# A change to a kernel

A Trainium2 kernel in Tile. Each change is traced through the code before it is run; then its result is given, and at the end why.

## The reference

~~~python
import jax, jax.numpy as jnp
from jax import lax
import numpy as np
D_MODEL = 1024
BATCH = 1
SEQ = 1024
DEPTH = 1
DEC_BATCH = 8
DEC_SEQ = 8
PAST_LEN = 8192
PAGE_SIZE = 128
D_MIX = D_MODEL
D_A = D_MIX // 2
A_HEADS = 8
A_HEAD_DIM = D_A // A_HEADS
CHUNK = 128
D_B = D_MIX // 4
CONV_B = 31
D_C = D_MIX - D_A - D_B
CONV_C = 3
D_IN = 2 * D_A + 2 * D_B + 3 * D_C
D_FF = 4 * D_MODEL
EPS = 1e-6
kernel_name = "hybrid_chunkmlp_conformerconv_shortconv_step"
def rmsnorm(x, g):
    xf = x.astype(jnp.float32)
    y = xf * lax.rsqrt(jnp.mean(xf * xf, axis=-1, keepdims=True) + EPS)
    return (y * g.astype(jnp.float32)).astype(x.dtype)
def layernorm(x, g, b):
    xf = x.astype(jnp.float32)
    mu = jnp.mean(xf, axis=-1, keepdims=True)
    var = jnp.mean(jnp.square(xf - mu), axis=-1, keepdims=True)
    y = (xf - mu) * lax.rsqrt(var + EPS)
    return (y * g.astype(jnp.float32) + b.astype(jnp.float32)).astype(x.dtype)
def causal_dwconv(xpad, w):
    return lax.conv_general_dilated(
        xpad, w[:, None, :].astype(xpad.dtype), window_strides=(1,), padding='VALID',
        dimension_numbers=('NWC', 'WIO', 'NWC'), feature_group_count=xpad.shape[-1])
def spatial_prompt(v, ws_tril, bias):
    n, t, _ = v.shape
    vc = v.reshape(n, t // CHUNK, CHUNK, A_HEADS, A_HEAD_DIM)
    mix = jnp.einsum('hts,ncshd->ncthd', ws_tril, vc) + bias.T[None, None, :, :, None]
    return mix.reshape(n, t, D_A)
def spatial_sample(v, ws_tril, bias):
    n, t, _ = v.shape
    p0 = PAST_LEN % CHUNK
    w = ws_tril[:, p0:p0 + t, p0:p0 + t]
    bb = bias[:, p0:p0 + t]
    vh = v.reshape(n, t, A_HEADS, A_HEAD_DIM)
    mix = jnp.einsum('hts,nshd->nthd', w, vh) + bb.T[None, :, :, None]
    return mix.reshape(n, t, D_A)
def mixer_block(h, hist_b, hist_c, spatial_fn, w_in, a_ln_g, a_ln_b, ws_tril, a_bias,
                b_conv_w, b_conv_b, b_ln_g, b_ln_b, c_conv_w, w_out):
    z = h @ w_in
    s = np.cumsum([D_A, D_A, D_B, D_B, D_C, D_C])
    za_u, za_v, zb_a, zb_g, zc_b, zc_c, zc_x = jnp.split(z, list(s), axis=-1)
    u = jax.nn.gelu(za_u)
    v = layernorm(jax.nn.gelu(za_v), a_ln_g, a_ln_b)
    ya = u * spatial_fn(v, ws_tril, a_bias)
    glu = zb_a * jax.nn.sigmoid(zb_g)
    xb = jnp.concatenate([hist_b, glu], axis=1)
    yb = causal_dwconv(xb, b_conv_w) + b_conv_b
    yb = jax.nn.silu(layernorm(yb, b_ln_g, b_ln_b))
    cx = zc_c * zc_x
    xc = jnp.concatenate([hist_c, cx], axis=1)
    yc = zc_b * causal_dwconv(xc, c_conv_w)
    y = jnp.concatenate([ya, yb, yc], axis=-1) @ w_out
    return (y, xb[:, xb.shape[1] - (CONV_B - 1):], xc[:, xc.shape[1] - (CONV_C - 1):], v)
def setup_inputs(seed: int = 0) -> dict:
    key = jax.random.key(seed)
    ks = jax.random.split(key, 24)
    nrm = lambda k, shp, sc: jax.random.normal(k, shp, jnp.float32) * sc
    return {
        "x_prompt": nrm(ks[0], (BATCH, SEQ, D_MODEL), 1.0),
        "x_sample": nrm(ks[1], (DEC_BATCH, DEC_SEQ, D_MODEL), 1.0),
        "state_conv_b": nrm(ks[2], (DEPTH, DEC_BATCH, CONV_B - 1, D_B), 0.5),
        "state_conv_c": nrm(ks[3], (DEPTH, DEC_BATCH, CONV_C - 1, D_C), 0.5),
        "norm1_g": 1.0 + nrm(ks[4], (DEPTH, D_MODEL), 0.02),
        "w_in": nrm(ks[5], (DEPTH, D_MODEL, D_IN), D_MODEL ** -0.5),
        "a_ln_g": 1.0 + nrm(ks[6], (DEPTH, D_A), 0.02),
        "a_ln_b": nrm(ks[7], (DEPTH, D_A), 0.02),
        "a_ws": nrm(ks[8], (DEPTH, A_HEADS, CHUNK, CHUNK), CHUNK ** -0.5),
        "a_bias": 1.0 + nrm(ks[9], (DEPTH, A_HEADS, CHUNK), 0.02),
        "b_conv_w": nrm(ks[10], (DEPTH, CONV_B, D_B), CONV_B ** -0.5),
        "b_conv_b": nrm(ks[11], (DEPTH, D_B), 0.02),
        "b_ln_g": 1.0 + nrm(ks[12], (DEPTH, D_B), 0.02),
        "b_ln_b": nrm(ks[13], (DEPTH, D_B), 0.02),
        "c_conv_w": nrm(ks[14], (DEPTH, CONV_C, D_C), CONV_C ** -0.5),
        "w_out": nrm(ks[15], (DEPTH, D_MIX, D_MODEL), D_MIX ** -0.5),
        "norm2_g": 1.0 + nrm(ks[16], (DEPTH, D_MODEL), 0.02),
        "w_ff1": nrm(ks[17], (DEPTH, D_MODEL, D_FF), D_MODEL ** -0.5),
        "w_ff2": nrm(ks[18], (DEPTH, D_FF, D_MODEL), D_FF ** -0.5),
        "norm_f_g": 1.0 + nrm(ks[19], (D_MODEL,), 0.02),
    }
def reference(x_prompt, x_sample, state_conv_b, state_conv_c, norm1_g, w_in, a_ln_g, a_ln_b,
              a_ws, a_bias, b_conv_w, b_conv_b, b_ln_g, b_ln_b, c_conv_w, w_out, norm2_g,
              w_ff1, w_ff2, norm_f_g):
    xp, xs = x_prompt, x_sample
    cb_p, cc_p, cb_s, cc_s, v_s = [], [], [], [], []
    for l in range(DEPTH):
        ws_tril = jnp.tril(a_ws[l])
        lw = (w_in[l], a_ln_g[l], a_ln_b[l], ws_tril, a_bias[l], b_conv_w[l], b_conv_b[l],
              b_ln_g[l], b_ln_b[l], c_conv_w[l], w_out[l])
        hp = rmsnorm(xp, norm1_g[l])
        zb = jnp.zeros((xp.shape[0], CONV_B - 1, D_B), xp.dtype)
        zc = jnp.zeros((xp.shape[0], CONV_C - 1, D_C), xp.dtype)
        yp, nbp, ncp, _ = mixer_block(hp, zb, zc, spatial_prompt, *lw)
        xp = xp + yp
        hp = rmsnorm(xp, norm2_g[l])
        xp = xp + jnp.square(jax.nn.relu(hp @ w_ff1[l])) @ w_ff2[l]
        hs = rmsnorm(xs, norm1_g[l])
        ys, nbs, ncs, vs = mixer_block(hs, state_conv_b[l], state_conv_c[l], spatial_sample, *lw)
        xs = xs + ys
        hs = rmsnorm(xs, norm2_g[l])
        xs = xs + jnp.square(jax.nn.relu(hs @ w_ff1[l])) @ w_ff2[l]
        cb_p.append(nbp); cc_p.append(ncp); cb_s.append(nbs); cc_s.append(ncs); v_s.append(vs)
    y_prompt = rmsnorm(xp, norm_f_g)
    y_sample = rmsnorm(xs, norm_f_g)
    new_conv_b_prompt = jnp.stack(cb_p)
    new_conv_c_prompt = jnp.stack(cc_p)
    new_conv_b_sample = jnp.stack(cb_s)
    new_conv_c_sample = jnp.stack(cc_s)
    new_chunk_v_sample = jnp.stack(v_s)
    return (y_prompt, y_sample, new_conv_b_prompt, new_conv_c_prompt, new_conv_b_sample, new_conv_c_sample, new_chunk_v_sample)
_first_inputs = setup_inputs
def setup_inputs(seed=0):
    import zlib
    import numpy as np
    out = dict(_first_inputs(seed))
    spreads = {}
    factors = {'a_ln_g': 2.731,
     'a_ln_b': 2.848,
     'a_bias': 7.147,
     'b_conv_b': 5.24,
     'b_ln_g': 8.0,
     'b_ln_b': 8.0,
     'norm2_g': 3.51,
     'norm_f_g': 2.854}
    for name, (base, spread) in spreads.items():
        noise = np.random.default_rng([zlib.crc32(name.encode()), seed]).standard_normal(out[name].shape)
        drawn = base * np.exp(spread * noise) if base else spread * noise
        out[name] = __import__('jax').numpy.asarray(drawn.astype(out[name].dtype))
    for name, factor in factors.items():
        out[name] = (out[name] * factor).astype(out[name].dtype)
    return out
_narrow_inputs = setup_inputs
def setup_inputs(seed=0):
    out = dict(_narrow_inputs(seed))
    wider = {'state_conv_c': 3.03,
     'a_ln_g': 3.07,
     'a_ln_b': 3.07,
     'a_bias': 3.92,
     'b_ln_g': 4.7,
     'b_ln_b': 4.11,
     'norm_f_g': 3.24}
    for name, times in wider.items():
        mean = out[name].mean()
        out[name] = (mean + times * (out[name] - mean)).astype(out[name].dtype)
    return out
_drawn_inputs = setup_inputs
def setup_inputs(seed=0):
    import zlib
    import numpy as np
    out = dict(_drawn_inputs(seed))
    spreads = {}
    factors = {}
    for name, (base, spread) in spreads.items():
        noise = np.random.default_rng([zlib.crc32(name.encode()), seed]).standard_normal(out[name].shape)
        drawn = base * np.exp(spread * noise) if base else spread * noise
        out[name] = __import__('jax').numpy.asarray(drawn.astype(out[name].dtype))
    for name, factor in factors.items():
        out[name] = (out[name] * factor).astype(out[name].dtype)
    return out
~~~

## The kernel

This version passes the check below. Parts that the changes do not touch are left out, as marked.

~~~python
from collections import deque
from contextlib import ExitStack
import concourse.bass as bass
import concourse.tile as tile
from concourse import mybir
from concourse._compat import with_exitstack
F32 = mybir.dt.float32
F32R = mybir.dt.float32r
AF = mybir.ActivationFunctionType
ALU = mybir.AluOpType
AX = mybir.AxisListType
P = 128
NT = 1088
NPR = 1024
CH = [(0, 384), (384, 384), (768, 320)]
KT = 8
# ... lines 17 to 22 stand in the diff
NSEQ = 8
TS = 8
GW = NCB + NPR + NSEQ * (NCB + TS)
XW = NCC + NPR + NSEQ * (NCC + TS)
C_G1, C_G2, C_GF, C_CB, C_LG, C_LB, C_WB, C_WC, C_AB = 0, 8, 16, 24, 26, 28, 30, 92, 98
NPAR = 102
@with_exitstack
def tile_trunk_step(ctx: ExitStack, tc: tile.TileContext, x, w, par, wst, wss, abias, lng, lnb, stb, stc,
                    y, nbp, ncp, nbs, ncs, nvs):
    nc = tc.nc
# ... lines 33 to 46 stand in the diff
    def f(ap):
        return ap.bitcast(F32)
    xr_dram = x.rearrange("(k p) t -> p k t", p=P)
    y_dram = y.rearrange("(k p) t -> p k t", p=P)
    parT = pool.tile([P, NPAR], F32, tag="par", name="parT")
    sp.dma_start(out=parT, in_=par)
    pexp = pool.tile([P, 13], F32, tag="pexp", name="pexp")
    means = pool.tile([P, 2], F32R, tag="means", name="means")
    mean1k = means[:, 0:1].to_broadcast([P, P])
    mean1k_f, mean256_f = (f(means[:, i:i + 1]).to_broadcast([P, P]) for i in range(2))
    rcmp = pool.tile([P, 34], F32, tag="rcmp", name="rcmp")
    rcol = pool.tile([P, 9], F32, tag="rcol", name="rcol")
    def pc(c, i):
        return parT[:, c + i:c + i + 1]
    def halves(a, hi, lo, lo_eng):
        act.activation(out=hi, in_=a, func=AF.Copy)
        lo_eng.tensor_tensor(out=lo, in0=a, in1=f(hi), op=ALU.subtract)
        return hi, lo
    def mean_rows(col, parts):
        n = parts[0].shape[1]
        st = bank()[:, :n]
        for i, a in enumerate(parts):
            pe.matmul(st, col, a, start=i == 0, stop=i == len(parts) - 1)
        return st
    def rstd_half(col, parts, tok, temp=scratch, how=None):
        n = tok[1]
        st = mean_rows(col, parts)
        sc = temp(F32, n)
        dve.transpose(out=sc, in_=st)
        return (how or rstd_pow)(tok, sc)
    def rstd_newton(tok, sc):
        t0, n = tok
        v = sc.rearrange("p (b j) -> p j b", j=32)
        m, r = v[:, 1], v[:, 2]
        y0 = rcmp[:, t0 // 32:(t0 + n) // 32]
        dve.tensor_scalar(out=m, in0=v[:, 0], scalar1=EPS, scalar2=None, op0=ALU.add)
        act.activation(out=r, in_=m, func=AF.Sqrt)
        dve.reciprocal(out=y0, in_=r)
        dve.tensor_tensor(out=r, in0=y0, in1=y0, op=ALU.mult)
        dve.scalar_tensor_tensor(out=r, in0=r, scalar=-0.5, in1=m, op0=ALU.mult, op1=ALU.mult)
        dve.scalar_tensor_tensor(out=y0, in0=r, scalar=1.5, in1=y0, op0=ALU.add, op1=ALU.mult)
    def rstd_pow(tok, sc):
        t0, n = tok
        b0, nb = t0 // 32, n // 32
        rc = rcmp[:, b0:b0 + nb]
        gp.tensor_scalar(out=rc, in0=sc[:, :n].rearrange("p (b j) -> p b j", j=32)[:, :, 0],
                         scalar1=EPS, scalar2=None, op0=ALU.add)
        gp.tensor_tensor(out=rc, in0=rc, in1=pexp[:, :nb], op=ALU.pow)
    def rstd_bcast(tok, out):
        t0, n = tok
        b0, nb = t0 // 32, n // 32
        dve.transpose(out=out.rearrange("p (b j) -> p b j", j=32),
                      in_=rcmp[:, b0:b0 + nb].unsqueeze(2).to_broadcast([P, nb, 32]))
    raws = {}
# ... lines 101 to 107 stand in the diff
        lo = ring.tile([P, 1024], F32R, tag="lo", name=nm("wlo")) if lo_t is None else lo_t
# ... lines 109 to 119 stand in the diff
    xl = [pool.tile([P, NT], F32R, tag=f"al{k}", name=f"xl{k}") for k in range(KT)]
    mix = pool.tile([P, 4, NT], F32, tag="cm", name="mix")
    rb = pool.tile([P, NT], F32, tag="rb", name="rb")
    XR = KT * CM
    bufA = pool.tile([P, 4352], F32, tag="cn", name="bufA")
    bufB = pool.tile([P, 4352], F32, tag="yh", name="bufB")
    bufV = pool.tile([P, 4352], F32R, tag="yl", name="bufV")
    wsS = pool.tile([P, 1088], F32R, tag="v", name="wsS")
    xraw = [bufA[:, :XR].rearrange("p (k t) -> p k t", k=KT), bufB[:, :XR].rearrange("p (k t) -> p k t", k=KT)]
    xraw.append(xraw[0])
# ... lines 130 to 137 left out
    gp.memset(f(ones_r), 1.0)
    gp.memset(f(means[:, 0:1]), 1.0 / 1024)
    gp.memset(f(means[:, 1:2]), 1.0 / 256)
    gp.memset(pexp, -0.5)
    wvh = [pool.tile([P, 1024], F32R, tag=f"yth{i}", name=f"wvh{i}") for i in range(4)]
    wvl = [pool.tile([P, 1024], F32R, tag=f"ytl{i}", name=f"wvl{i}") for i in range(4)]
    def x_load(c, k0, k1):
        t0, n = CH[c]
        sp.dma_start(out=xraw[c][:, k0:k1, :n], in_=xr_dram[:, k0:k1, t0:t0 + n])
    def x_split(c, k):
        t0, n = CH[c]
        src = xraw[c][:, k, :n]
        act.activation(out=xh[k][:, t0:t0 + n], in_=src, func=AF.Copy, scale=pc(C_G1, k))
        dve.scalar_tensor_tensor(out=xl[k][:, t0:t0 + n], in0=src, scalar=pc(C_G1, k),
                                 in1=f(xh[k][:, t0:t0 + n]), op0=ALU.mult, op1=ALU.subtract)
    def x_sq(c, k):
        n = CH[c][1]
        act.activation(out=xraw[c][:, k:k + 2, :n], in_=xraw[c][:, k:k + 2, :n], func=AF.Square)
    def x_sum(c):
        t0, n = CH[c]
        v = xraw[c]
        if c < 2:
            dve.tensor_reduce(out=rb[:, t0:t0 + n], in_=v[:, :, :n].rearrange("p k t -> p t k"), op=ALU.add, axis=AX.X)
            return
        return [lambda a=a, o=o: gp.tensor_tensor(out=o, in0=v[:, 0:a, :n] if a > 1 else v[:, 0, :n],
                                                  in1=v[:, a:2 * a, :n] if a > 1 else v[:, 1, :n], op=ALU.add)
                for a, o in ((4, v[:, 0:4, :n]), (2, v[:, 0:2, :n]), (1, rb[:, t0:t0 + n]))]
    def x_half(c):
        t0, n = CH[c]
# ... lines 167 to 171 left out
    def x_rcol(c):
        t0 = CH[c][0]
        xpow.pop(c)()
        i0, b0 = 3 * c, t0 // 32
# ... lines 176 to 191 left out
    def v_tile(i, mid=None, at=6):
# ... lines 193 to 202 left out
        gp.tensor_scalar(out=t[:, 1:2], in0=t[:, 7:8], scalar1=EPS, scalar2=None, op0=ALU.add)
        gp.tensor_tensor(out=t[:, 1:2], in0=t[:, 1:2], in1=pexp[:, 0:1], op=ALU.pow)
# ... lines 205 to 214 left out
    def v_mix(i):
# ... lines 216 to 229 left out
        else:
            ps = bank()
            wsv = [wsS[64:128, 512 * m:512 * m + 512].rearrange("p (h t) -> p h t", h=8) for m in range(2)]
# ... lines 233 to 247 left out
    for kp in range(4):
        if kp == 0:
            raws[0] = ring.tile([P, 1024], F32, tag="raw", name="wv0")
# ... lines 251 to 258 left out
    wsr = ring.tile([P, 1024], F32, tag="raw", name="wsr")
    sp.dma_start(out=wsr, in_=wst)
    wsr2 = ring.tile([P, 1024], F32, tag="raw", name="wsr2")
    sp.dma_start(out=wsr2[64:128, :512], in_=wss)
    sp.dma_start(out=lngT, in_=lng.partition_broadcast(P))
    raw = raws.pop(0)
# ... lines 265 to 267 left out
        (dve if k else gp).tensor_tensor(out=wvl[0][:, s], in0=raw[:, s], in1=f(wvh[0][:, s]), op=ALU.subtract)
# ... lines 269 to 304 left out
        sp.dma_start(out=abT[64 * h:64 * h + 64], in_=abias[h].partition_broadcast(64))
    sp.dma_start(out=lnbT[64:128], in_=lnb.partition_broadcast(64))
    wv3 = wsr.rearrange("p (h t) -> p h t", h=8)
    gp.affine_select(out=wv3, in_=wv3, pattern=[[0, 8], [1, P]], channel_multiplier=-1, base=0,
                     compare_op=ALU.is_ge, fill=0.0)
    ws3 = wsr2[64:128, :512].rearrange("p (h t) -> p h t", h=8)
    gp.affine_select(out=ws3, in_=ws3, pattern=[[0, 8], [1, 64]], channel_multiplier=-1, base=0,
                     compare_op=ALU.is_ge, fill=0.0)
    act.activation(out=bufV[:, 2048:3072], in_=wsr, func=AF.Copy)
    gp.tensor_tensor(out=bufV[:, 3072:4096], in0=wsr, in1=f(bufV[:, 2048:3072]), op=ALU.subtract)
# ... lines 315 to 318 left out
    gp.tensor_tensor(out=wsS[64:128, 512:1024], in0=wsr2[64:128, :512], in1=f(wsS[64:128, 0:512]), op=ALU.subtract)
# ... lines 320 to 328 left out
    for m in range(2):
        ps = bank()
        pe.matmul(ps, ones_r, bufV[:, 2048 + 512 * m:2560 + 512 * m], start=True, stop=False)
        pe.matmul(ps, ones_r, bufV[:, 3072 + 512 * m:3584 + 512 * m], start=False, stop=True)
        for j in range(2):
            for h in range(2):
                q = slice(64 * h, 64 * h + 64)
                a = abT[q, 2 * m + j]
                dve.scalar_tensor_tensor(out=a, in0=ps[q, P * (2 * j + h):P * (2 * j + h) + P],
                                         scalar=parT[q, C_AB + 2 * m + j:C_AB + 2 * m + j + 1], in1=a,
                                         op0=ALU.mult, op1=ALU.add)
# ... lines 340 to 348 left out
    split(4, dve)
    load(6)
# ... lines 351 to 366 left out
    for c in range(3):
        rstd_bcast(CH[c], rb[:, CH[c][0]:sum(CH[c])])
    bg = deque()
    credit = [0.0]
    def pop(n):
        credit[0] += n
        while credit[0] >= 1:
            credit[0] -= 1
            if bg:
                bg.popleft()()
            if bgs:
                bgs.popleft()()
# ... lines 379 to 387 stand in the diff
        nxt[0] += 1
        if now:
            ahead(j)
        body(wts.pop(j))
    def wsl(wt, k):
        return hl(wt, slice(P * k, P * k + P))
    def xs(c, k):
        t0, n = CH[c]
        return xh[k][:, t0:t0 + n], xl[k][:, t0:t0 + n]
    def in_job(evac, extra=None, npop=0):
        def body(wt):
            for c in range(3):
                t0, n = CH[c]
                ps = bank()
                for k in range(KT):
                    mm3(ps[:, :n], wsl(wt, k), xs(c, k), k == 0, k == KT - 1)
                if extra:
                    extra(c)
                evac(c, ps[:, :n], slice(t0, t0 + n), n)
                pop(npop)
        job(body)
# ... lines 409 to 413 left out
    bgs = deque()
    def g_sl(ft, c):
        t0, n = CH[c]
        m = min(n, NPR - t0)
        out = [(slice(0, m), glu[:, ft, NCB + t0:NCB + t0 + m])]
        if t0 + n > NPR:
            out.append((slice(m, n), glu[:, ft, NCB + NPR:].rearrange("p (n t) -> p n t", n=NSEQ)[:, :, NCB:]))
        return out
    def x_sl(cx, ft, c):
        t0, n = CH[c]
        m = min(n, NPR - t0)
        out = [(slice(0, m), cx[:, ft, NCC + t0:NCC + t0 + m])]
        if t0 + n > NPR:
            out.append((slice(m, n), cx[:, ft, NCC + NPR:].rearrange("p (n t) -> p n t", n=NSEQ)[:, :, NCC:]))
# ... lines 428 to 430 left out
    def conv31(ft):
# ... lines 432 to 434 left out
        def tap(j):
            w, src, d = pc(C_WB, 31 * ft + j), glu[:, ft, j:j + NPR], dst[:, :NPR]
# ... lines 437 to 440 left out
        def tap_s(j):
            w, src = pc(C_WB, 31 * ft + j), smp[:, :, j:j + TS]
# ... lines 443 to 461 left out
    def g_evac(ft):
        def ev(c, ps, s, n):
            sc = scratch()
# ... lines 465 to 474 left out
    ya = [None, None]
    yb = [None, None]
    yc = [None, None]
    def u_evac(ut):
        def ev(c, ps, s, n):
            sc = scratch()
# ... lines 481 to 510 left out
        sp.dma_start(out=seq, in_=buf[:, :, NPR:NPR + hist])
# ... lines 512 to 514 left out
    ya[0] = pool.tile([P, 4, NT], F32R, tag="yh", name="yah")
    ya[1] = pool.tile([P, 4, NT], F32R, tag="yl", name="yal")
# ... lines 517 to 529 left out
        sp.dma_start(out=cx[:, ft, NCC + NPR:].rearrange("p (n t) -> p n t", n=NSEQ)[:, :, :NCC], in_=stcd[:, ft])
    yc[0] = [pool.tile([P, NT], F32R, tag=f"yth{2 + i}", name=f"ych{i}") for i in range(2)]
    yc[1] = [pool.tile([P, NT], F32R, tag=f"ytl{2 + i}", name=f"ycl{i}") for i in range(2)]
    def c_evac(ft):
        def ev(c, ps, s, n):
            sc = scratch()
# ... lines 536 to 554 left out
    def b_evac(ft):
        def ev(c, ps, s, n):
            sc = scratch()
# ... lines 558 to 564 left out
    def ln_steps(c):
        t0, n = CH[c]
        s = slice(t0, t0 + n)
        def a():
            gp.tensor_tensor(out=lnm[:, :n], in0=accs[0][:, s], in1=accs[1][:, s], op=ALU.add)
        def b():
            st = mean_rows(mean256_f, [lnm[:, :n]])
            q = [lnq[:, :n], scratch(F32, n)]
            for ft in range(2):
                dve.tensor_tensor(out=accs[ft][:, s], in0=accs[ft][:, s], in1=st, op=ALU.subtract)
                act.activation(out=q[ft], in_=accs[ft][:, s], func=AF.Square)
            dve.tensor_tensor(out=q[0], in0=q[0], in1=q[1], op=ALU.add)
        def d():
            rstd_half(mean256_f, [lnq[:, :n]], CH[c])
        def e():
            bc = scratch()
            rstd_bcast(CH[c], bc[:, :n])
            for ft in range(2):
                dve.tensor_tensor(out=accs[ft][:, s], in0=accs[ft][:, s], in1=bc[:, :n], op=ALU.mult)
                act.activation(out=accs[ft][:, s], in_=accs[ft][:, s], func=AF.Silu, scale=pc(C_LG, ft),
                               bias=pc(C_LB, ft))
        def g():
            for ft in range(2):
                act.activation(out=yb[0][ft][:, s], in_=accs[ft][:, s], func=AF.Copy)
                dve.tensor_tensor(out=yb[1][ft][:, s], in0=accs[ft][:, s], in1=f(yb[0][ft][:, s]), op=ALU.subtract)
# ... lines 590 to 592 left out
    ln_slots = [[(ln_at.index(k - 2 * c), c) for c in range(3) if k - 2 * c in ln_at] for k in range(10)]
    def ln_slot():
        if ln_slots:
            for i, c in ln_slots.pop(0):
                ln[c][i]()
    for ft in range(2):
        if ft:
            lo_of[0] = dve
            pop(len(bg) + 1)
            credit[0] = 0.0
            bg.extend([lambda: None] * PAD + [ln_slot] * 10)
        rate = 1 if ft else RATE
        in_job(c_evac(ft), npop=rate)
        in_job(cx_evac(ft), npop=rate)
        if ft:
            tails(cx, NCC, ncpd, ncsd)
# ... lines 609 to 618 stand in the diff
        for k in range(4):
# ... lines 620 to 655 stand in the diff
    load(nxt[0] + 3)
# ... lines 657 to 800 stand in the diff
    import numpy as np
    c = np.ascontiguousarray
    x = np.concatenate([i["x_prompt"].reshape(1024, 1024), i["x_sample"].reshape(64, 1024)], 0)
    w_in = i["w_in"][0]
    def cols(m):
        k, n = m.shape
        t = m.reshape(8, 128, n // 128, 128)
        return [t[:, :, j].transpose(1, 0, 2).reshape(128, 1024) for j in range(n // 128)]
    ws = []
    wv = w_in[:, 512:1024].reshape(4, 2, 128, 512)
    ws += [wv[j].transpose(1, 0, 2).reshape(128, 1024) for j in range(4)]
    u, a, g = cols(w_in[:, :512]), cols(w_in[:, 1024:1280]), cols(w_in[:, 1280:1536])
    b, cc, xx = cols(w_in[:, 1536:1792]), cols(w_in[:, 1792:2048]), cols(w_in[:, 2048:2304])
# ... lines 814 to 823 stand in the diff
           pp(i["b_ln_b"][0])]
    for m in (i["b_conv_w"][0], i["c_conv_w"][0]):
        par += [m[:, :128].T, m[:, 128:].T]
    par.append(pp(i["a_ln_b"][0]))
    a_ws = i["a_ws"][0]
    wss = np.zeros((8, 8, 8, 8, 8), np.float32)
    for n in range(8):
        wss[n, :, :, n] = a_ws[:, :8, :8].transpose(2, 0, 1)
    return {
        "x": c(x.T), "w": c(np.stack(ws)), "par": c(np.concatenate(par, 1)),
        "wst": c(a_ws.transpose(2, 0, 1).reshape(128, 1024)), "wss": c(wss.reshape(64, 512)),
        "abias": c(i["a_bias"][0].reshape(4, 2, 128).transpose(1, 0, 2)),
# ... lines 836 to 838 left out
def _unlayout(r):
    y = r["y"].T
    return (y[:1024].reshape(1, 1024, 1024), y[1024:].reshape(8, 8, 1024), r["nbp"].T[None, None],
            r["ncp"].T[None, None], r["nbs"].transpose(1, 2, 0)[None], r["ncs"].transpose(1, 2, 0)[None],
            r["nvs"].reshape(1, 8, 8, 512))
def kernel(**inputs):
# ... lines 845 to 849 left out
    for name, a in _layout({k: np.asarray(v) for k, v in inputs.items()}).items():
        arrays[f"in_{name}"] = a
        args.append(nc.dram_tensor(f"in_{name}", a.shape, mybir.dt.from_np(a.dtype), kind="ExternalInput").ap())
    for name, shape in _OUTS:
        args.append(nc.dram_tensor(f"out_{name}", shape, F32, kind="ExternalOutput").ap())
# ... lines 855 to 857 left out
    return _unlayout({name: r.results[0][f"out_{name}"] for name, _ in _OUTS})
~~~

## The check

Each version is built for the chip and then run in the instruction-level simulator with its race detector on. The run must end, and the outputs must be finite and agree with the reference within bounds. A version can fail by a data race, a semaphore race, a deadlock, NaN or inf, wrong values, a read of memory that it has not written, or a refusal by the build. The simulator fills memory that was never written with NaN and refuses most reads of bytes that still belong to an earlier tile. Tile gives a tile its slot at its first write; tiles of one tag take their slots in the order in which the code first writes them, while other ready work may be reordered; a deadlock over slots is found when the kernel is built.

## Change 1, to the kernel above

~~~diff
--- before.py
+++ after.py
@@ -17,6 +17,9 @@
 CM = 384
 EPS = 1e-6
 RATE = 2.4
+SEQ = list(range(26)) + list(range(18, 26))
+H = 272
+G2 = 2 * H
 PAD = 3
 NCB = 30
 NCC = 2
@@ -33,14 +36,26 @@
     pool = ctx.enter_context(tc.tile_pool(name="main", bufs=1))
     ring = ctx.enter_context(tc.tile_pool(name="ring", bufs=2))
     scr = ctx.enter_context(tc.tile_pool(name="scr", bufs=3))
-    psum = ctx.enter_context(tc.tile_pool(name="psum", bufs=8, space=bass.MemoryType.PSUM))
+    first = ctx.enter_context(ExitStack())
+    psum = first.enter_context(tc.tile_pool(name="psum", bufs=8, space=bass.MemoryType.PSUM))
+    dram = ctx.enter_context(tc.tile_pool(name="dram", bufs=1, space=bass.MemoryType.DRAM))
     ctx.enter_context(tc.manual_schedule())
     act, dve, gp, pe, sp = nc.scalar, nc.vector, nc.gpsimd, nc.tensor, nc.sync
     cnt = [0]
     def nm(s):
         cnt[0] += 1
         return f"{s}_{cnt[0]}"
+    pairs = []
+    def pair(i):
+        return pairs[0].tile([P, 1024], F32, tag=f"pp{i % 4}", name=nm("pp"))
+    turn = [0]
+    at_bank = []
+    def new_pair():
+        turn[0] += 1
+        return pair(turn[0])
     def bank():
+        if pairs:
+            return (pair(at_bank.pop(0)) if at_bank else new_pair())[:, :512]
         return psum.tile([P, 512], F32, tag="mm", name=nm("mm"))
     def scratch(dt=F32, n=CM):
         return scr.tile([P, CM], dt, tag="scr", name=nm("scr"))[:, :n]
@@ -101,7 +116,7 @@
     wts = {}
     def load(i, tag="raw"):
         raws[i] = ring.tile([P, 1024], F32, tag=tag, name=nm("raw"))
-        sp.dma_start(out=raws[i], in_=w[i])
+        sp.dma_start(out=raws[i], in_=w[SEQ[i]])
     def split(i, lo_eng, hi_t=None, lo_t=None):
         raw = raws.pop(i)
         hi = ring.tile([P, 1024], F32R, tag="hi", name=nm("whi")) if hi_t is None else hi_t
@@ -109,11 +124,11 @@
         act.activation(out=hi, in_=raw, func=AF.Copy)
         lo_eng.tensor_tensor(out=lo, in0=raw, in1=f(hi), op=ALU.subtract)
         wts[i] = (hi, lo)
-    def mm3(ps, a, b, first, last):
+    def mm3(ps, a, b, first, last, chain=False):
         (ah, al), (bh, bl) = a, b
-        pe.matmul(ps, ah, bh, start=first, stop=False)
-        pe.matmul(ps, ah, bl, start=False, stop=False)
-        pe.matmul(ps, al, bh, start=False, stop=last)
+        pe.matmul(ps, ah, bh, start=first, stop=False, skip_group_check=chain)
+        pe.matmul(ps, ah, bl, start=False, stop=False, skip_group_check=chain)
+        pe.matmul(ps, al, bh, start=False, stop=last, skip_group_check=chain)
     def hl(t, s):
         return t[0][:, s], t[1][:, s]
     xh = [pool.tile([P, NT], F32R, tag=f"ah{k}", name=f"xh{k}") for k in range(KT)]
@@ -379,9 +394,9 @@
     nxt = [4]
     lo_of = [gp]
     def ahead(j):
-        if j + 1 < 90:
+        if j + 1 < len(SEQ):
             split(j + 1, lo_of[0])
-        if j + 3 < 90:
+        if j + 3 < len(SEQ):
             load(j + 3)
     def job(body, now=True):
         j = nxt[0]
@@ -609,10 +624,11 @@
         in_job(b_evac(ft), npop=rate)
     ysrc = [((ya[0][:, k], ya[1][:, k])) for k in range(4)] + \
            [(yb[0][i], yb[1][i]) for i in range(2)] + [(yc[0][i], yc[1][i]) for i in range(2)]
-    wo2 = [pool.tile([P, 1024], F32R, tag=f"a{m}7", name=f"wo2{m}") for m in "hl"]
-    x2h = [pool.tile([P, NT], F32R, tag=f"ah{k}", name=f"x2h{k}") for k in range(KT - 1)]
-    x2l = [pool.tile([P, NT], F32R, tag=f"al{k}", name=f"x2l{k}") for k in range(KT - 1)]
+    wo2 = [pool.tile([P, NT], F32R, tag=f"a{m}7", name=f"wo2{m}")[:, :1024] for m in "hl"]
     rb2 = pool.tile([P, NT], F32, tag="rb", name="rb2")
+    first.close()
+    pairs.append(ctx.enter_context(tc.tile_pool(name="pairs", bufs=1, space=bass.MemoryType.PSUM)))
+    x2d = dram.tile([KT, P, NT], F32, tag="x2d", name="x2d")
     x2 = []
     def x2_load(tag):
         t = pool.tile([P, 4, NT], F32, tag=tag, name=f"x2_{tag}")
@@ -620,36 +636,85 @@
             a = (4 * len(x2) + k) * P
             sp.dma_start(out=t[:, k], in_=x[a:a + P, :])
         x2.append(t)
-    def out_evac(fo, c, ps):
-        t0, n = CH[c]
-        s = slice(t0, t0 + n)
+    def gs(g):
+        return slice(G2 * g, G2 * g + G2)
+    def both(ps, gr=(0, 1)):
+        return ps.rearrange("p (g t) -> p g t", g=2)[:, gr[0]:gr[-1] + 1, :H]
+    def halfs(a, gr=(0, 1)):
+        return a.rearrange("p (g t) -> p g t", g=2)[:, gr[0]:gr[-1] + 1]
+    def out_part(ps, wt, g, ks, first, last):
+        for h in range(2):
+            t0 = G2 * g + H * h
+            for k in ks:
+                mm3(ps[:, 512 * h:512 * h + H], wsl(wt, k), hl(ysrc[k], slice(t0, t0 + H)),
+                    first and k == ks[0], last and k == ks[-1])
+    def out_evac(fo, g, ps):
+        s = gs(g)
         xx = x2[fo // 4][:, fo % 4, s]
-        dve.tensor_tensor(out=xx, in0=ps, in1=xx, op=ALU.add)
-        act.activation(out=x2h[fo][:, s], in_=xx, func=AF.Copy, scale=pc(C_G2, fo))
-        dve.scalar_tensor_tensor(out=x2l[fo][:, s], in0=xx, scalar=pc(C_G2, fo), in1=f(x2h[fo][:, s]),
-                                 op0=ALU.mult, op1=ALU.subtract)
-        sc = rb2[:, s] if fo == 0 else scratch()[:, :n]
-        gp.tensor_tensor(out=sc, in0=xx, in1=xx, op=ALU.mult)
+        dve.tensor_tensor(out=halfs(xx), in0=both(ps), in1=halfs(xx), op=ALU.add)
+        sc = rb2[:, s] if fo == 0 else vv[0][:, G2 * (fo % 2):G2 * (fo % 2) + G2]
+        act.activation(out=sc, in_=xx, func=AF.Square)
         if fo:
             gp.tensor_tensor(out=rb2[:, s], in0=rb2[:, s], in1=sc, op=ALU.add)
+        sp.dma_start(out=x2d[fo, :, s], in_=xx)
+    npart = {}
+    def norm_half(g):
+        npart[g] = halves(rb2[:, gs(g)], ya[0][:, 0, gs(g)], ya[0][:, 1, gs(g)], dve)
+    def norm_stat(g, i):
+        o, n = ((0, 288), (288, 256))[i]
+        tok = (G2 * g + o, n)
+        rstd_half(mean1k, [a[:, o:o + n] for a in npart[g]], tok, how=rstd_newton)
+        rstd_bcast(tok, rb2[:, tok[0]:tok[0] + n])
+    xops = [[], []]
+    def xop(g, s):
+        return xops[g][s]
+    def y_slots():
+        yt = [pool.tile([P, 4 * NT], F32R, tag=t, name=f"xb_{t}") for t in ("yh", "yl")]
+        xops[1] += [(yt[i][:, o:o + NT], yt[i][:, o + NT:o + 2 * NT]) for i in range(2) for o in (0, 2 * NT)]
+        xops[1] += [tuple(pool.tile([P, NT], F32R, tag=f"yt{m}{i}", name=f"xb{m}{i}") for m in "hl") for i in range(3)]
+    def quart(a):
+        return a.rearrange("p (k t) -> p k t", k=4)
+    def xq(g, kh, th):
+        t0 = G2 * g + H * th
+        return x2[kh][:, :, t0:t0 + H]
+    def x_norm(g, k):
+        xx = x2[k // 4][:, k % 4, gs(g)]
+        dve.scalar_tensor_tensor(out=xx, in0=xx, scalar=pc(C_G2, k), in1=rb2[:, gs(g)], op0=ALU.mult, op1=ALU.mult)
+    def x_plain(g, s, src, lo_eng):
+        hi, lo = xop(g, s)
+        act.activation(out=quart(hi), in_=src, func=AF.Copy)
+        lo_eng.tensor_tensor(out=quart(lo), in0=src, in1=quart(f(hi)), op=ALU.subtract)
+    def x_comb(g, out, a, b, eng):
+        eng.tensor_tensor(out=xq(g, *out), in0=xq(g, *a), in1=xq(g, *b), op=ALU.subtract)
+    def x_ops(g):
+        return [lambda: [x_norm(g, k) for k in (0, 1)], lambda: [x_norm(g, k) for k in (2, 3)],
+                lambda: x_plain(g, 0, xq(g, 0, 0), dve),
+                lambda: [x_norm(g, k) for k in (4, 5)], lambda: [x_norm(g, k) for k in (6, 7)],
+                lambda: x_plain(g, 1, xq(g, 1, 0), dve),
+                lambda: x_comb(g, (0, 0), (0, 1), (0, 0), dve),
+                lambda: x_plain(g, 5, xq(g, 1, 1), gp),
+                lambda: x_comb(g, (0, 1), (1, 1), (0, 1), gp),
+                lambda: x_comb(g, (1, 1), (1, 1), (0, 0), dve),
+                lambda: x_plain(g, 2, xq(g, 1, 1), dve),
+                lambda: x_plain(g, 3, xq(g, 0, 0), dve),
+                lambda: x_comb(g, (1, 0), (1, 0), (1, 1), gp),
+                lambda: x_plain(g, 4, xq(g, 0, 1), dve),
+                lambda: x_plain(g, 6, xq(g, 1, 0), dve)]
     x2_load("cm")
     held = []
-    def out_part(ps, wt, c, ks, first, last):
-        t0, n = CH[c]
-        for k in ks:
-            mm3(ps[:, :n], wsl(wt, k), hl(ysrc[k], slice(t0, t0 + n)), first and k == ks[0], last and k == ks[-1])
+    vv = []
     def out_first(wt):
-        for c in range(3):
-            ps = bank()
-            out_part(ps, wt, c, [0, 1, 2, 3, 6, 7], True, False)
-            held.append((wt, c, ps))
-            pop(1)
-    def out_job(fo):
+        ps = new_pair()
+        out_part(ps, wt, 0, [0, 1, 2, 3, 6, 7], True, False)
+        held.append((wt, ps))
+        pop(3)
+    def out_job(fo, g, hook=None):
         def body(wt):
-            for c in range(3):
-                ps = bank()
-                out_part(ps, wt, c, range(KT), True, True)
-                out_evac(fo, c, ps[:, :CH[c][1]])
+            ps = new_pair()
+            out_part(ps, wt, g, range(KT), True, True)
+            out_evac(fo, g, ps)
+            if hook:
+                hook()
         return body
     job(out_first)
     split(nxt[0] + 1, dve, *wo2)
@@ -657,144 +722,291 @@
     job(out_first, now=False)
     pop(len(bg))
     x2_load("cn")
-    for i, (wt, c, ps) in enumerate(held):
-        out_part(ps, wt, c, [4, 5], False, True)
-        out_evac(i // 3, c, ps[:, :CH[c][1]])
-    job(out_job(2))
-    x2h.append(pool.tile([P, NT], F32R, tag="ah7", name="x2h7"))
-    x2l.append(pool.tile([P, NT], F32R, tag="al7", name="x2l7"))
-    for fo in range(3, KT):
-        job(out_job(fo))
-    gh = pool.tile([P, 4, NT], F32R, tag="yh", name="gh")
-    gl = pool.tile([P, 4, NT], F32R, tag="yl", name="gl")
-    sqh = pool.tile([P, NT], F32R, tag="yth0", name="sqh")
-    sql = pool.tile([P, NT], F32R, tag="ytl0", name="sql")
-    def ff1_evac(j, c, ps):
-        t0, n = CH[c]
-        s = slice(t0, t0 + n)
-        r = scratch(F32, n)
-        dve.scalar_tensor_tensor(out=r, in0=ps[:, :n], scalar=0.0, in1=rb2[:, s], op0=ALU.max, op1=ALU.mult)
-        act.activation(out=gh[:, j, s], in_=r, func=AF.Square)
-        gp.tensor_tensor(out=r, in0=r, in1=r, op=ALU.mult)
-        return lambda: dve.tensor_tensor(out=gl[:, j, s], in0=r, in1=f(gh[:, j, s]), op=ALU.subtract)
-    def x2s(c, k):
-        t0, n = CH[c]
-        return x2h[k][:, t0:t0 + n], x2l[k][:, t0:t0 + n]
-    def ff1_job(j, k_outer=False, hook=None):
-        def body(wt):
-            if k_outer:
-                ps = [bank() for _ in range(3)]
-                for k in range(KT):
-                    for c in range(3):
-                        mm3(ps[c][:, :CH[c][1]], wsl(wt, k), x2s(c, k), k == 0, k == KT - 1)
-                    if k == 0:
-                        parts = [halves(rb2[:, t0:t0 + n], sqh[:, t0:t0 + n], sql[:, t0:t0 + n], gp) for t0, n in CH]
-                    if k == 6:
-                        for c in range(3):
-                            rstd_half(mean1k, parts[c], CH[c], how=rstd_newton)
-                lo = []
-                for c in range(3):
-                    rstd_bcast(CH[c], rb2[:, CH[c][0]:sum(CH[c])])
-                    lo.append(ff1_evac(j, c, ps[c]))
-                for op in lo:
-                    op()
-                return
-            for c in range(3):
-                ps = bank()
-                for k in range(KT):
-                    mm3(ps[:, :CH[c][1]], wsl(wt, k), x2s(c, k), k == 0, k == KT - 1)
-                ff1_evac(j, c, ps)()
-                if hook:
-                    hook(c)
-        return body
-    def ff2_unit(wt, fo, tok, mid=None):
-        t0, n = tok
-        ps = bank()
-        for k in range(4):
-            if k == 2 and mid:
-                mid()
-            a = 256 * k + P * (fo % 2)
-            mm3(ps[:, :n], hl(wt, slice(a, a + P)), (gh[:, k, t0:t0 + n], gl[:, k, t0:t0 + n]), k == 0, k == 3)
-        xx = x2[fo // 4][:, fo % 4, t0:t0 + n]
-        dve.tensor_tensor(out=xx, in0=ps[:, :n], in1=xx, op=ALU.add)
-        return xx
-    def ff2_job(q):
-        def body(wt):
-            for fo in (2 * q, 2 * q + 1):
-                for c in range(3):
-                    ff2_unit(wt, fo, CH[c])
-        return body
-    for b in range(8):
-        for j in range(4):
-            if b == 7 and j == 3:
-                break
-            job(ff1_job(j, b == 0 and j == 0))
-        if b < 7:
-            for q in range(4):
-                job(ff2_job(q))
-    j = nxt[0]
-    w2 = []
-    def w2_split(i):
-        ht = pool.tile([P, 1024], F32R, tag=f"yth{i}", name=f"w2h{i}")
-        lt = pool.tile([P, 1024], F32R, tag=f"ytl{i}", name=f"w2l{i}")
-        if j + 1 + i not in raws:
-            load(j + 1 + i)
-        split(j + 1 + i, dve, ht, lt)
-        w2.append((ht, lt))
-    w2_split(0)
-    ff1_job(3, hook=lambda c: w2_split(c + 1))(wts.pop(j))
-    fin = pool.tile([P, NT], F32, tag="rb", name="fin")
-    CF = [(0, 384), (384, 416), (800, 288)]
-    ntmp = [0]
-    def tmp(dt, n):
-        ntmp[0] += 1
-        return pool.tile([P, 416], dt, tag=f"al{ntmp[0] % 8}", name=nm("tmp"))[:, :n]
-    def finish(c, fo, eng, q):
-        t0, n = CF[c]
-        s = slice(t0, t0 + n)
-        xx = x2[fo // 4][:, fo % 4, s]
-        eng.tensor_tensor(out=xx, in0=xx, in1=fin[:, s], op=ALU.mult)
-        q.dma_start(out=y_dram[:, fo, s], in_=xx)
-    last = bank()
-    def sum_part(i, a):
-        pe.matmul(last[:, :CF[2][1]], mean1k_f, a, start=i == 0, stop=i == 3)
-    for c in range(3):
-        t0, n = CF[c]
-        s = slice(t0, t0 + n)
-        sqs = {}
-        def early():
-            sum_part(0, fin[:, s])
-            sum_part(1, sqs[5])
-        for fo in range(KT):
-            xx = ff2_unit(w2[fo // 2], fo, CF[c], early if c == 2 and fo == 7 else None)
-            sqs[fo] = sc = fin[:, s] if fo == 0 else tmp(F32, n)
-            act.activation(out=sc, in_=xx, func=AF.Square)
-            if fo and (c < 2 or fo < 5):
-                gp.tensor_tensor(out=fin[:, s], in0=fin[:, s], in1=sc, op=ALU.add)
-            if c < 2 or fo < 6:
-                act.activation(out=xx, in_=xx, func=AF.Copy, scale=pc(C_GF, fo))
-            if c and fo == 0:
-                m = CF[c - 1][1]
-                parts = halves(fin[:, t0 - m:t0], tmp(F32R, m), tmp(F32R, m), gp)
-            if c and fo == 2:
-                rstd_half(mean1k, parts, CF[c - 1], tmp, rstd_newton)
-            if c and fo == 4:
-                rstd_bcast(CF[c - 1], fin[:, CF[c - 1][0]:t0])
-            if c and fo >= 4:
-                i = fo - 4
-                finish(c - 1, 2 * i, dve, sp)
-                finish(c - 1, 2 * i + 1, dve, sp)
-    sum_part(2, sqs[6])
-    sum_part(3, sqs[7])
-    for fo in (6, 7):
-        xx = x2[1][:, fo % 4, s]
+    vv.append(pool.tile([P, NT], F32, tag="v", name="vv"))
+    for i, (wt, ps) in enumerate(held):
+        out_part(ps, wt, 0, [4, 5], False, True)
+        out_evac(i, 0, ps)
+    for fo in range(2, KT):
+        job(out_job(fo, 0))
+    todo = deque([lambda: norm_half(0), lambda: None, lambda: None, lambda: (norm_stat(0, 0), norm_stat(0, 1))])
+    xops[0] += [tuple(pool.tile([P, NT], F32R, tag=f"a{m}{i}", name=f"xa{m}{i}") for m in "hl") for i in range(7)]
+    todo.extend(x_ops(0))
+    def some(n):
+        for _ in range(n):
+            if todo:
+                todo.popleft()()
+    for fo in range(KT - 2):
+        job(out_job(fo, 1, lambda: some(3)))
+    gd = [dram.tile([7, P, G2], F32, tag=f"gd{p}", name=f"gd{p}") for p in range(16)]
+    wraw = [None, None]
+    wslot = list(wo2)
+    stemp = [None]
+    UNITS = 32
+    def unit_load(u):
+        for i in range(2):
+            sp.dma_start(out=wraw[u % 2][i], in_=w[26 + 2 * u + i])
+    def wop(u, s):
+        v = wslot[s] if u < UNITS - 1 else last_slot(s)
+        return v[:, :512], v[:, 512:]
+    def prep(u, s):
+        a1, a2 = wraw[u % 2]
+        a11, a12, a21, a22 = a1[:, :512], a1[:, 512:], a2[:, :512], a2[:, 512:]
+        hi, lo = wop(u, s)
+        s2 = stemp[0]
+        if s == 2:
+            dve.tensor_tensor(out=a21, in0=a11, in1=a21, op=ALU.subtract)
+            dve.tensor_tensor(out=s2, in0=a22, in1=a21, op=ALU.subtract)
+        if s == 3:
+            dve.tensor_tensor(out=a11, in0=s2, in1=a11, op=ALU.add)
+            dve.tensor_tensor(out=a12, in0=a12, in1=s2, op=ALU.subtract)
+        src = [a11, a12, s2, a11, a21, a12, a22][s]
+        act.activation(out=hi, in_=src, func=AF.Copy)
+        dve.tensor_tensor(out=lo, in0=src, in1=f(hi), op=ALU.subtract)
+        if s == 6 and u + 2 < UNITS:
+            unit_load(u + 2)
+    ST = [0, 2, 4, 6, 8, 10, 12, 14, 1, 3, 5, 9, 11, 13, 15]
+    stn = [0]
+    def x2_slot(i):
+        return x2[i // 8].rearrange("p k t -> p (k t)")[:, G2 * (i % 8):G2 * (i % 8) + G2]
+    def stage_slot():
+        stn[0] += 1
+        return x2_slot(ST[(stn[0] - 1) % 15])
+    banks = {}
+    stg = {}
+    def ps_of(u, name):
+        if (u, name) not in banks:
+            banks[u, name] = pair(3 * u + "abc".index(name))
+        return banks[u, name]
+    CHAIN = ["a", "c", "a", "b", "a", "b", "a"]
+    OPENS = [True, True, False, True, False, False, False]
+    def ff1_mm(u, s, gr):
+        hi, lo = wop(u, s)
+        ps = ps_of(u, CHAIN[s])
+        for g in gr:
+            xh_, xl_ = xop(g, s)
+            for k in range(4):
+                c, t = slice(128 * k, 128 * k + 128), slice(H * k, H * k + H)
+                mm3(ps[:, 512 * g:512 * g + H], (hi[:, c], lo[:, c]), (xh_[:, t], xl_[:, t]),
+                    OPENS[s] and k == 0, k == 3, not OPENS[s])
+    def ff1_out(u, s, gr):
+        ps = both(ps_of(u, CHAIN[s]), gr)
+        def slot(name):
+            if (u, name) not in stg:
+                stg[u, name] = stage_slot()
+            return stg[u, name], halfs(stg[u, name], gr)
+        def square(name, add):
+            c = slot(name)[1]
+            dve.tensor_tensor(out=c, in0=ps, in1=slot(add)[1], op=ALU.add)
+            dve.scalar_tensor_tensor(out=c, in0=c, scalar=0.0, in1=c, op0=ALU.max, op1=ALU.mult)
+        def spill(name, i):
+            if gr[-1]:
+                sp.dma_start(out=gd[u][i], in_=slot(name)[0])
+        if s == 0:
+            act.activation(out=slot("p0")[1], in_=ps, func=AF.Copy)
+        elif s == 1:
+            square("g11", "p0")
+            spill("g11", 0)
+        elif s == 2:
+            act.activation(out=slot("u2")[1], in_=ps, func=AF.Copy)
+        elif s == 3:
+            act.activation(out=slot("p3")[1], in_=ps, func=AF.Copy)
+        elif s == 4:
+            square("g22", "p3")
+            spill("g22", 5)
+        elif s == 5:
+            square("g12", "u2")
+            g12, g11, g22, t1, t2 = (slot(n)[1] for n in ("g12", "g11", "g22", "t1", "t2"))
+            gp.tensor_tensor(out=t1, in0=g12, in1=g11, op=ALU.subtract)
+            gp.tensor_tensor(out=t2, in0=g22, in1=t1, op=ALU.subtract)
+            gp.tensor_tensor(out=g12, in0=g22, in1=g12, op=ALU.subtract)
+            spill("t1", 3)
+            spill("t2", 2)
+            spill("g12", 4)
+        else:
+            g21, t2 = slot("g21")[1], slot("t2")[1]
+            act.activation(out=g21, in_=ps, func=AF.Relu)
+            gp.tensor_tensor(out=g21, in0=g21, in1=g21, op=ALU.mult)
+            spill("g21", 1)
+            gp.tensor_tensor(out=t2, in0=g21, in1=t2, op=ALU.subtract)
+            spill("t2", 6)
+    GS = []
+    def g_slots():
+        GS.extend(xops[1][:2])
+        for i in range(2, 7):
+            GS.extend((xops[0][i], xops[1][i]))
+    def gop(b, s):
+        return GS[(7 * b + s) % 12]
+    def last_slot(s):
+        return GS[(8, 8, 9, 9, 10, 10, 11)[s]][(0, 1, 0, 1, 0, 1, 0)[s]][:, :1024]
+    def g_load(b, s):
+        lo = f(gop(b, s)[1])
+        for i in range(2):
+            sp.dma_start(out=lo[:, G2 * i:G2 * i + G2], in_=gd[2 * b + i][s])
+    def g_split(b, s, lo_eng):
+        hi, lo = gop(b, s)
+        act.activation(out=hi, in_=f(lo), func=AF.Copy)
+        lo_eng.tensor_tensor(out=lo, in0=f(lo), in1=f(hi), op=ALU.subtract)
+    acc0 = []
+    def acc_new():
+        acc0.extend(pool.tile([P, NT], F32, tag=t, name=f"acc_{t}") for t in ("ah0", "al0", "ah1", "al1"))
+    def acc(fo):
+        return acc0[fo] if fo < 4 else x2[1][:, fo - 4]
+    TAGS = {"a": 0, "c": 2, "b": 2}
+    def ps2(u, q, name, g0):
+        key = (u, q, name, g0)
+        if key not in banks:
+            i = (2 * (u % 2) + TAGS[name] + q) % 4
+            banks[key] = pair(i), i
+        return banks[key][0]
+    def ff2_mm(u, s, q, gr):
+        b = (u - 16) // 2
+        hi, lo = wop(u, s)
+        gh, gl = gop(b, s)
+        ps = ps2(u, q, CHAIN[s], gr[0] if len(gr) == 1 else 0)
+        for g in gr:
+            for i in range(2):
+                c, t = slice(128 * (2 * i + q), 128 * (2 * i + q) + 128), slice(G2 * i + H * g, G2 * i + H * g + H)
+                mm3(ps[:, 512 * g:512 * g + H], (hi[:, c], lo[:, c]), (gh[:, t], gl[:, t]), OPENS[s] and i == 0, i == 1, not OPENS[s])
+    TO = [(0, 0), (0, 0), (0, 1), (1, 1), (1, 1), (0, 1), (1, 0)]
+    NEW = [True, False, True, True, False, False, True]
+    def ff2_out(u, s, q, gr):
+        i, th = TO[s]
+        ps = both(ps2(u, q, CHAIN[s], gr[0] if len(gr) == 1 else 0), gr)
+        a = acc(2 * (u % 2) + q + 4 * i).rearrange("p (g h t) -> p h g t", g=2, h=2)[:, th, gr[0]:gr[-1] + 1]
+        if u < 18 and NEW[s]:
+            act.activation(out=a, in_=ps, func=AF.Copy)
+        else:
+            dve.tensor_tensor(out=a, in0=ps, in1=a, op=ALU.add)
+    steps = [(0, s, (g,)) for g in range(2) for s in range(7)]
+    steps += [(u, s, (0, 1)) for u in range(1, UNITS - 2) for s in range(7)]
+    steps += [(u, s, (g,)) for g in range(2) for u in (UNITS - 2, UNITS - 1) for s in range(7)]
+    first_use, last_use = {}, {}
+    for i, (u, s, gr) in enumerate(steps):
+        first_use.setdefault((u, s), i)
+        last_use[u, s] = i
+    beside = {}
+    def at(i, job_):
+        beside.setdefault(i, []).append(job_)
+    LEAD = 4
+    when = {}
+    for u in range(UNITS):
+        for s in range(7):
+            if u == 0:
+                i = -1
+            else:
+                before = (u - 1, s) if u < UNITS - 1 else (UNITS - 3, (2, 2, 3, 3, 4, 4, 5)[s])
+                i = max(last_use[before] + 1, first_use[u, s] - LEAD)
+            when[u, s] = max(i, when.get((u, s - 1), when.get((u - 1, 6), -1)))
+            if when[u, s] >= 0:
+                at(when[u, s], lambda u=u, s=s: prep(u, s))
+    free = [0, 1, 2, 2, 3, 3, 4]
+    for s in range(7):
+        i = last_use[15, free[s]]
+        at(i + 1, lambda s=s: g_load(0, s))
+        at(i + 3 if s < 6 else i + 2, lambda s=s: g_split(0, s, gp if s % 2 else dve))
+    for b in range(1, 8):
+        i0 = first_use[14 + 2 * b, 0]
+        for s in range(7):
+            li = i0 + (1 + s if s < 5 else s + 4)
+            at(li, lambda b=b, s=s: g_load(b, s))
+            at(i0 + (5, 6, 8, 9, 11, 12, 13)[s], lambda b=b, s=s: g_split(b, s, gp))
+    for fo in range(8):
+        at(first_use[19 + fo, 0], lambda fo=fo: gp.dma_start(out=acc(fo), in_=x2d[fo], accum_op=ALU.add))
+    fin = [None]
+    tmps = [0]
+    def tmp():
+        tmps[0] += 1
+        return x2_slot(tmps[0] % 8)
+    def fin_sq(g, fo):
+        xx = acc(fo)[:, gs(g)]
+        sc = fin[0][:, gs(g)] if fo == 0 else tmp()
+        act.activation(out=sc, in_=xx, func=AF.Square)
+        if fo:
+            (gp if g == 0 else dve).tensor_tensor(out=fin[0][:, gs(g)], in0=fin[0][:, gs(g)], in1=sc, op=ALU.add)
         act.activation(out=xx, in_=xx, func=AF.Copy, scale=pc(C_GF, fo))
-    tr = tmp(F32, n)
-    dve.transpose(out=tr, in_=last[:, :n])
-    rstd_newton(CF[2], tr)
-    rstd_bcast(CF[2], fin[:, s])
+    def fin_half(g):
+        npart[g] = halves(fin[0][:, gs(g)], *(v[:, gs(g)] for v in GS[0]), gp if g == 0 else dve)
+    def fin_stat(g, i):
+        o, n = ((0, 288), (288, 256))[i]
+        tok = (G2 * g + o, n)
+        rstd_half(mean1k, [a[:, o:o + n] for a in npart[g]], tok, how=rstd_newton)
+        rstd_bcast(tok, fin[0][:, tok[0]:tok[0] + n])
+    def fin_out(g, fo, eng, q):
+        xx = acc(fo)[:, gs(g)]
+        eng.tensor_tensor(out=xx, in0=xx, in1=fin[0][:, gs(g)], op=ALU.mult)
+        q.dma_start(out=y_dram[:, fo, gs(g)], in_=xx)
+    e0 = first_use[UNITS - 1, 6] + 1
+    for k, fos in enumerate(((0, 1), (4, 5), (2, 3), (6, 7))):
+        at((e0 - 7, e0 - 6, e0, e0)[k], lambda fos=fos: [fin_sq(0, fo) for fo in fos])
+    def fin_stats0():
+        at_bank.extend(banks[UNITS - 2, q, "c", 1][1] for q in range(2))
+        fin_stat(0, 0)
+        fin_stat(0, 1)
+    at(e0 + 1, lambda: fin_half(0))
+    at(e0 + 2, fin_stats0)
+    for fo in range(8):
+        at(e0 + 5 + fo, lambda fo=fo: fin_out(0, fo, gp, sp))
+    at(e0 + 8, lambda: [fin_sq(1, fo) for fo in (0, 1)])
+    at(e0 + 9, lambda: [fin_sq(1, fo) for fo in (4, 5)])
+    def run(i):
+        u, s, gr = steps[i]
+        if u < 16:
+            ff1_mm(u, s, gr)
+        else:
+            for q in range(2):
+                ff2_mm(u, s, q, gr)
+        for job_ in beside.pop(i, []):
+            job_()
+        if u < 16:
+            ff1_out(u, s, gr)
+        else:
+            for q in range(2):
+                ff2_out(u, s, q, gr)
+    def begin():
+        wraw[0] = [ring.tile([P, 1024], F32, tag="raw", name=f"wraw{i}") for i in range(2)]
+        unit_load(0)
+        prep(0, 0)
+        prep(0, 1)
+        some(2)
+    job(out_job(KT - 2, 1, begin))
+    job(out_job(KT - 1, 1, lambda: some(len(todo))))
+    for i in range(2):
+        wslot.append(ring.tile([P, 1024], F32R, tag="hi", name=f"wsh{i}"))
+        wslot.append(ring.tile([P, 1024], F32R, tag="lo", name=f"wsl{i}"))
+    stemp[0] = vv[0][:, 0:512]
+    for s in range(2, 6):
+        prep(0, s)
+    wslot.append(pool.tile([P, NT], F32R, tag="v", name="wsv")[:, :1024])
+    prep(0, 6)
+    stemp[0] = x2_slot(7)[:, :512]
+    y_slots()
+    wraw[1] = [pool.tile([P, NT], F32, tag=f"yt{m}3", name=f"wrawo{m}")[:, :1024] for m in "hl"]
+    g_slots()
+    unit_load(1)
+    todo.extend(x_ops(1))
+    for i in range(len(steps)):
+        if i == 1:
+            norm_half(1)
+        if i == 2:
+            at_bank.extend((3, 3))
+            norm_stat(1, 0)
+            norm_stat(1, 1)
+        if 2 <= i < 7:
+            some(3)
+        if i == first_use[16, 0]:
+            acc_new()
+        if i == first_use[UNITS - 2, 0]:
+            fin[0] = pool.tile([P, NT], F32, tag="rb", name="fin")
+        run(i)
+    fin_sq(1, 2)
+    fin_sq(1, 3)
+    fin_sq(1, 6)
+    fin_sq(1, 7)
+    fin_half(1)
+    fin_stat(1, 0)
+    fin_stat(1, 1)
     for fo in range(KT):
-        finish(2, fo, gp if fo % 3 == 2 else dve, act if fo % 2 else sp)
+        fin_out(1, fo, gp if fo % 3 == 2 else dve, act if fo % 2 else sp)
 _OUTS = [("y", (1024, NT)), ("nbp", (256, 30)), ("ncp", (256, 2)), ("nbs", (256, 8, 30)), ("ncs", (256, 8, 2)),
          ("nvs", (64, 512))]
 def _layout(i):
@@ -814,10 +1026,12 @@
     ws += [g[0], a[0], g[1], a[1]] + u + [cc[0], xx[0], b[0], cc[1], xx[1], b[1]]
     ws += cols(i["w_out"][0])
     f1 = cols(i["w_ff1"][0])
-    w2 = i["w_ff2"][0].reshape(8, 4, 128, 4, 256)
-    for blk in range(8):
-        ws += f1[4 * blk:4 * blk + 4]
-        ws += [w2[blk, :, :, q].transpose(1, 0, 2).reshape(128, 1024) for q in range(4)]
+    for j in range(16):
+        ws += f1[2 * j:2 * j + 2]
+    w2 = i["w_ff2"][0].reshape(8, 2, 2, 128, 2, 2, 2, 128)
+    for b in range(8):
+        for h in range(2):
+            ws += [w2[b, :, :, :, o, h].transpose(2, 1, 0, 3, 4).reshape(128, 1024) for o in range(2)]
     def pp(v):
         return v.reshape(-1, 128).T
     par = [pp(i["norm1_g"][0]), pp(i["norm2_g"][0]), pp(i["norm_f_g"]), pp(i["b_conv_b"][0]), pp(i["b_ln_g"][0]),
~~~

### Trace

1. Hunks in order.
   - `SEQ` has 34 entries (w_out twice); `H`=272 and `G2`=544.
   - PSUM: the 8-bank pool is closed by `first.close()` and replaced by four two-bank `pp0..pp3` tiles. A DRAM pool is added for `x2d` and `gd0..15`.
   - `load` and `ahead` follow `SEQ`; `mm3` gains `skip_group_check`.
   - The out-projection becomes two token groups of 544. `x2h`/`x2l` disappear, and rb2 normalisation moves before FF1.
   - FF1 and FF2 become 32 units of seven products (Winograd form). G operands are staged in `x2` slots, spilled to `gd`, and reloaded.
   - The tail (`fin_*`) is rewritten.
   - `_layout` reorders w_ff1 and w_ff2.

2. Weight stream. Do the jobs match 34 entries? Entries 0..17 serve the value and input stages. Two `out_first` jobs use 18 and 19, `out_job(2..7, 0)` uses 20..25, and the second pass `out_job(0..7, 1)` uses 26..33, which map to `w[18..25]`. `load(nxt[0] + 3)` and the limits in `ahead` stay below 34. Unit u reads `w[26 + 2u + i]`, the last being 26+63=89, and the layout holds 26+32+32=90. The counts agree.

3. FF1 left operands. `prep` at s=2 makes a21 = A11−A21 (S3) and s2 = A22−S3 = A21+A22−A11 (S2). At s=3, a11 = S2+A11 = S1 and a12 = A12−S2 = S4. The sources are A11, A12, S2, S1, S3, S4, A22. For s=0 and s=1 the list holds `None` at index 2, but it is not selected. Correct.

4. FF1 right operands from `x_ops`:
   - slots 0 and 1 are B11 and B21;
   - (0,0) becomes T1=B12−B11, slot 5 is B22, and (0,1) becomes T3=B22−B12;
   - (1,1) becomes T2=B22−T1, going to slot 2; T1 goes to slot 3;
   - (1,0) becomes B21−T2 (minus T4), going to slot 6; T3 goes to slot 4.

   Each source is read before it is overwritten in program order.

5. Chains. `CHAIN` a holds P1, then U2 (s=2), U3 (s=4), and C21 (s=6). c holds P2. b holds P5, then P5+P3. `ff1_out` forms C11=p0+P2, C22=U3+p3, and C12=u2+(P5+P3). All four are right. Can the chains accumulate after a read? `OPENS` starts a, c and b once per unit and group. The Trainium skill's PSUM page says a matmul without `first_mm` adds where the bit is set, and that engine reads and writes leave the bits alone. Each group sits in its own bank (`512 * g`), so the second group's start clears only its own bank.

6. Unit pairs in PSUM. Unit 0 takes pp0, pp1, pp2; unit 1 takes pp3, pp0, pp1. At i=2 `norm_stat(1, …)` pops index 3 twice, and pp3 is not otherwise used until unit 1. This raises no slot cycle.

7. Staging during the pending group-1 x operations. `ST` begins with even slots, which are the g=0 halves of x2[0] and x2[1], already consumed by `x_ops(0)`. Unit 0 names p0, g11, u2, p3, g22, g12, t1, t2, which makes eight. The ninth, g21 at step 6, takes slot 1 (group 1). By then `some(3)` at steps 2..6 has issued all 15 group-1 operations, so Tile orders the reuse. `stemp` at slot 7 is first written by `prep(1,2)`, placed at max(last_use[0,2]+1=10, …), also later. Closed by those placements.

8. Does the spill carry the right bytes when unit 0 runs one group at a time? `steps = [(0, s, (g,)) for g in range(2) for s in range(7)]`, so steps 0..6 are g=0 and steps 7..13 are g=1. `spill` acts only `if gr[-1]:`, so nothing is sent in steps 0..6, and the whole 544-wide slot is sent in steps 7..13.
   - Step 5 (s=5, g=0): `t2` columns 0..271 receive T2 = g22−t1. `spill("t2", 2)` is skipped because gr[-1]=0.
   - Step 6 (s=6, g=0): `gp.tensor_tensor(out=t2, in0=g21, in1=t2, op=ALU.subtract)` replaces those same columns with g21−T2. `spill("t2", 6)` is skipped.
   - Step 12 (s=5, g=1): columns 272..543 receive T2, then `spill("t2", 2)` sends all 544 columns to `gd[0][2]`. Columns 0..271 now hold g21−T2 rather than T2.
   - Step 13: columns 272..543 become g21−T2 and `gd[0][6]` is sent, correct in both halves.

   `slot` uses the key `(u, name)`, so both groups share one slot, and no other line stores T2 of g=0. The other names survive: g12 is rewritten once within s=5 and only its final value is spilled; t1, g11, g22 and g21 are not rewritten after their last formation.

9. Is `gd[0][2]` consumed? `g_load(0, 2)` reads `gd[2 * b + i][s]` with b=0, i=0, s=2, and `ff2_mm` for units 16 and 17 uses it at s=2 as the S2·T2 product. In `ff2_mm`, group g=0 reads `slice(G2 * i, G2 * i + H)`, exactly the damaged columns for i=0. The chain a result feeds `TO` entries (0,1), (1,1) and (1,0) at s=2, 4, 6. So three of the four output blocks for the g=0 halves are affected: in tokens 0..543, outputs receive S2·(g21−2·T2) as an error from 128 of the hidden rows in this product. All terms are finite and are squares of activations scaled by norm2_g near 3.5, so the error is not rounding-sized.

10. Units 1..29 run with gr=(0,1), where s=5 spills index 2 before s=6 rewrites t2, and Tile keeps that write-after-read order. The defect is confined to unit 0.

11. Other places. `wslot` gets 2+4+1=7 entries before `prep(0,6)`. `GS` holds 12 pairs, used modulo 12. `norm_half(0)` writes `ya[0]` only in group-0 columns, which the later group-1 jobs do not read. At i=1 `norm_half(1)` writes the old `yh` tile; the new `xb_yh` is first written at step 2, after `norm_stat(1)` has read it. The accumulating `x2d` add is issued from `gp`, the queue the DMA page requires for accumulation. `NEW` copies for u<18 initialise each `acc` block before any add. `fin_stats0` pops `banks[30, q, "c", 1]`, created at e0+1, before the pop at e0+2. The total SBUF space cannot be formed from the printed lines.

12. Ranking. No build refusal, cycle, or unordered access was found in what is printed. Step 8 is certain on every schedule, since it is a program-order overwrite that dependency tracking preserves. Tokens in the first group should come out finite but wrong in y, so the forecast is wrong values.

Verdict before the run: it gives wrong values (chance of passing: 5 in 100).

### Result

The version gave wrong values.

~~~text
output 0 (1, 1024, 1024): relative error 4.864e-01 (under 2e-2 is asked for); farthest at (0, 59, 984): 12.560456275939941 for 0.5662915706634521
output 1 (8, 8, 1024): relative error 1.611e-06 (under 2e-2 is asked for); farthest at (1, 5, 267): 7.011784553527832 for 7.0118088722229
output 2 (1, 1, 30, 256): relative error 6.716e-07 (under 2e-2 is asked for); farthest at (0, 0, 16, 129): -1.5212597846984863 for -1.5212570428848267
output 3 (1, 1, 2, 256): relative error 8.227e-07 (under 2e-2 is asked for); farthest at (0, 0, 1, 84): -3.2463865280151367 for -3.246381998062134
output 4 (1, 8, 30, 256): relative error 3.638e-07 (under 2e-2 is asked for); farthest at (0, 7, 25, 255): -1.1503655910491943 for -1.1503690481185913
output 5 (1, 8, 2, 256): relative error 8.070e-07 (under 2e-2 is asked for); farthest at (0, 6, 0, 73): 4.529716491699219 for 4.52972412109375
output 6 (1, 8, 8, 512): relative error 7.893e-07 (under 2e-2 is asked for); farthest at (0, 1, 5, 292): 7.9016828536987305 for 7.901707649230957
~~~

## Trying a fix

Step 8 found this fault. Output 0's relative error 4.864e-01, farthest at token 59, lies in group 0; output 1, wholly in group 1, is at 1.611e-06. A repair can send unit 0's `t2` half before step 6 rewrites it; spilling each group's columns as formed does so.

~~~diff
--- before.py
+++ after.py
@@ -800,6 +800,6 @@
             dve.scalar_tensor_tensor(out=c, in0=c, scalar=0.0, in1=c, op0=ALU.max, op1=ALU.mult)
         def spill(name, i):
-            if gr[-1]:
-                sp.dma_start(out=gd[u][i], in_=slot(name)[0])
+            r = slice(H * gr[0], H * gr[-1] + H)
+            sp.dma_start(out=gd[u][i, :, r], in_=slot(name)[0][:, r])
         if s == 0:
             act.activation(out=slot("p0")[1], in_=ps, func=AF.Copy)
~~~

For unit 0 the slices are 0..271 and 272..543, so `spill("t2", 2)` precedes the rewrite in both groups and Tile makes that rewrite wait for the read. Other units still send 544 columns. The seven added DMAs need no new tile. Two writers now fill one `gd[0]` row before its load, a dependency that Tile should track. The accuracy of output 1 speaks against a second numeric fault. Chance of passing: 94 in 100.

The patched version passed the check.

The run passed, so the patched `spill` cures the fault. The seven extra transfers follow from the code, and the run bears out that each `gd[0]` row may be filled in two parts; the patched version was not run on a chip. The rewrite of `t2` for group 0 now waits for its own transfer, which the data needs. Given up is unit 0's single 544-column store per row. No other place needs mending.

## Why change 1 failed

A store sends what its source holds by the last write before it in program order; Tile keeps that order and does not bring back an overwritten value. The rule comes from the code. Before the change, `ff1_evac` wrote each chunk's result straight into its own columns of `gh` and `gl`, and no deferred store stood between. A chip obeying this order would send the same wrong bytes (not run).

The trace in hindsight. The forecast was right, by the real cause. Step 8 decided it, and step 9 carried it to three of four blocks. Step 10's range is too wide: units 16..29 go to `ff2_out` and spill nothing, so its claim about the spill holds for units 1..15. Step 3's `None` at index 2 holds for unit 0 alone: `stemp[0]` is a tile slice before any later unit is prepared, and at s=0 and s=1 that entry is not selected in any unit. Recounted and matching: 34 `SEQ` entries, 90 weight tiles, 15 group-1 operations issued by step 6, 12 `GS` pairs. The result settles step 11's open SBUF total, since the version built and ran. The patched version supports steps 3 to 6: it changes only `spill`, sends the same columns as before for units 1..15, and passes. The sample tokens alone bear out less, since they lie in the second token half of group 1, whose FF2 blocks (0,1) and (1,1) take neither the s=1 nor the s=6 product. Step 12's absence of cycles or unordered accesses is borne out too, as only values failed.

To carry over. When stores from a reused staging slot are deferred to the last of several column groups, check each slot for a second value written under the same name, and run the group-at-a-time trip by hand, since the joint trip hides the overwrite.
